# A change to a kernel

A Trainium2 kernel in raw Bass. Each change is traced through the code before it is run; then its result is given, and at the end why.

## The inputs

From the reference program:

~~~python
D_MODEL = 1024
BATCH = 1
SEQ = 512
DEPTH = 1
MEM_LEN = 256
HG_HEADS = 4
HG_KEY_DIM = 128
HG_VAL_DIM = 128
HG_KW = HG_HEADS * HG_KEY_DIM
HG_VW = HG_HEADS * HG_VAL_DIM
HG_CHUNK = 64
ATT_Q_HEADS = 8
ATT_KV_HEADS = 2
ATT_GROUP = ATT_Q_HEADS // ATT_KV_HEADS
ATT_HEAD_DIM = 64
ATT_QW = ATT_Q_HEADS * ATT_HEAD_DIM
ATT_KVW = ATT_KV_HEADS * ATT_HEAD_DIM
WINDOW = 128
ATT_BLOCK = 128
ROPE_THETA = 500000.0
ROT_DIM = ATT_HEAD_DIM // 4
MEM_HEADS = 4
MEM_HEAD_DIM = D_MODEL // MEM_HEADS
D_FF = 2816
CONV_WIDTH = 3
NORM_EPS = 1e-6
IN_SPLITS = (HG_KW, HG_KW, HG_KW, HG_VW, HG_VW, ATT_QW, ATT_KVW, ATT_KVW, D_MODEL, D_MODEL)
IN_COLS = sum(IN_SPLITS)
SPLIT_IDX = [int(c) for c in np.cumsum(IN_SPLITS)[:-1]]
CHUNK = 64
Q_BLOCK = 128
EPS = 1e-6
MLA_HEADS = 8
MLA_NOPE = 64
MLA_ROPE = 32
MLA_V = 64
MLA_Q_RANK = 384
MLA_KV_RANK = 256
ROPE_BASE = 10000.0
MLA_WIDTH = MLA_HEADS * MLA_V
DSA_HEADS = 8
DSA_HEAD_DIM = 64
DSA_WIDTH = DSA_HEADS * DSA_HEAD_DIM
def setup_inputs(seed=0):
    out = dict(first_inputs(seed))
    for name, value in second_inputs(seed + 1).items():
        if name != "x":
            out[name + "_2"] = value
    return out
def setup_inputs(seed=0):
    import zlib
    import numpy as np
    out = dict(_drawn_inputs(seed))
    spreads = {}
    factors = {'norm_mix': 4.625,
     'lower_bounds': 3.299,
     'hg_norm': 6.87,
     'attn_sink': 8.0,
     'norm_mem': 8.0,
     'norm_mem_kv': 8.0,
     'norm_ffn': 3.68,
     'conv_b': 8.0,
     'final_norm': 2.766,
     'norm_g_2': 4.432,
     'g_q_lat_2': 8.0,
     'g_kv_lat_2': 8.0}
    for name, (base, spread) in spreads.items():
        noise = np.random.default_rng([zlib.crc32(name.encode()), seed]).standard_normal(out[name].shape)
        drawn = base * np.exp(spread * noise) if base else spread * noise
        out[name] = __import__('jax').numpy.asarray(drawn.astype(out[name].dtype))
    for name, factor in factors.items():
        out[name] = (out[name] * factor).astype(out[name].dtype)
    return out
~~~

## The kernel

This version passes the check below. Parts that the changes do not touch are left out, as marked.

~~~python
from contextlib import ExitStack
import numpy as np
import concourse.bass as bass
from concourse import mybir
F32, F32R, I32 = mybir.dt.float32, mybir.dt.float32r, mybir.dt.int32
ACT = mybir.ActivationFunctionType
ALU = mybir.AluOpType
AX = mybir.AxisListType
P = 128
S = 512
ST = S // P
D = 1024
# ... lines 13 to 18 left out
HG_HEADS = 4
HG_SCALE = 128 ** -0.5
LEVELS = 7
HALF = P // 2
# ... lines 23 to 28 left out
MEM_HEADS = 4
# ... lines 30 to 37 left out
REL_BUCKETS = 32
REL_MAX = 128
TOEP = 640
BLK = 8
RAW = 4
# ... lines 43 to 53 left out
STREAM = [
# ... lines 55 to 61 left out
    ("k_rope", [1]), ("z_a", [1] * 4), ("uq", [1, 0] * 3), ("ukv_k", [1, 0] * 2), ("ukv_v", [1, 0, 0, 0] * 2),
# ... lines 63 to 67 left out
for _name, _need in STREAM:
    FIRST[_name] = len(ENDS)
    for _k in _need:
        _slots += _k
        ENDS.append(_slots)
SLOTS = -(-_slots // RAW) * RAW
def running(table):
    at, n = {}, 0
    for name, count in table:
        at[name] = n
        n += count
# ... lines 79 to 83 left out
SPLIT, _ = running([("mix", DC), ("rec", 4), ("att", 4), ("merged", DC), ("memory", DC), ("mem", DC),
                    ("mem_out", DC), ("ffn", DC), ("hidden", FC), ("mix2", DC), ("q_lat", 3),
                    ("c_kv", 2), ("y_a", 4), ("y_b", 4), ("merged2", DC)])
NORMS = ["mix", "memory", "mem", "ffn", "final", "mix2", "q_lat", "c_kv", "out"]
CHUNKS = {n: {"q_lat": 3, "c_kv": 2}.get(n, DC) for n in NORMS}
SQUARE, _ = running([(n, CHUNKS[n]) for n in NORMS])
ADDED, _ = running([(n, CHUNKS[n] - 1) for n in NORMS])
TURNED, _ = running([(f"head{h}", 1) for h in range(HG_HEADS)] + [("v_a", 1)] + [(f"mem{h}", 2) for h in range(MEM_HEADS)]
                    + [("w_idx", 1), ("ukv_v", 4), ("v_b", 4)])
SILU, _ = running([("q_r", 4), ("g_r", 4), ("z_a", 4), ("z_b", 4)])
HALF_DONE, _ = running([("rec_mix", DC // 2), ("att_mix", DC // 2), ("uq", 3), ("ukv_k", 2), ("ukv_v", 2),
                        ("a_mix", DC // 2), ("b_mix", DC // 2)])
ROTATE, _ = running([("first", 5), ("second", 3)])
def band(i):
    return max(0, i - 1), min(ST, i + 2)
# ... lines 99 to 108 stand in the diff
for _n in ("mla", "dsa"):
# ... lines 110 to 120 stand in the diff
    return DSA_ITEMS[2 + x // 2] if x % 2 == 0 else (None, 0)
STEP_AT = [32 * i // 12 for i in range(12)]
def mix_steps(x):
# ... lines 124 to 137 stand in the diff
def build(nc, stream, xT, memT, pos, vecs, ident_d, const_r, const_a, const_d, sink_d, relb_d, gvec, x1_d, outT):
    with ExitStack() as ctx:
        def sem(name):
            return ctx.enter_context(nc.semaphore(name))
        top = [1152]
        def place(name, shape, dt=F32, at=None):
            size = 4 * int(np.prod(shape[1:]))
            off = -(-top[0] // 32) * 32 if at is None else at
            assert off + size <= 229344, (name, off + size)
            if at is None:
                top[0] = off + size
            return nc.alloc_sbuf_tensor_at(name, shape, dt, offset=off)
        hT0 = top[0]
# ... lines 151 to 153 left out
        ring = place("ring", [P, RAW, BLK * P])
# ... lines 155 to 159 left out
        sq0 = -(-top[0] // 32) * 32
        sq = place("sq", [P, 2, S])
        sums0 = -(-top[0] // 32) * 32
# ... lines 163 to 168 left out
        stat = place("stat", [P, 4, 8])
        lbs = place("lbs", [P, 64])
        sinks = place("sinks", [P, 8])
# ... lines 172 to 197 left out
        top[0] = gla0
# ... lines 199 to 202 left out
        wx0 = top[0]
# ... lines 204 to 212 left out
        top[0] = OVER
# ... lines 214 to 225 left out
        assert top[0] <= wx0 + 4 * DC * S
        top[0] = OVER
# ... lines 228 to 233 left out
        top[0] = OVER
        cD = place("cD", [P, COLS_D])
        selm = place("selm", [P, 9 * P])
        wtok = place("wtok", [P, ST, IDX_HEADS])
# ... lines 238 to 249 stand in the diff
        ckv = place("ckv", [P, 2, S])
        qlH = place("qlH", [P, 3, S], F32R)
# ... lines 252 to 264 stand in the diff
        kp = place("kp", [P, S])
        ki = place("ki", [P, S])
        kiz = place("kiz", [P, 4, S])
        top[0] = b0
# ... lines 269 to 271 left out
        zb = place("zb", [P, 4, S], at=hT0 + 16 * S)
        top[0] = d0
        toep = place("toep", [P, 4, S])
# ... lines 275 to 281 stand in the diff
        mg2H = place("mg2H", [P, DC, S], F32R, at=late0 + 4 * 8 * S)
        pair = [ctx.enter_context(nc.psum_tensor(f"pair{i}", [P, 2 * S], F32)) for i in range(4)]
        def bank(b):
            return pair[b // 2][:, S * (b % 2):S * (b % 2) + S]
# ... lines 286 to 292 left out
        def c_d(name, a, b):
            return cD[:, AT_D[name] + a:AT_D[name] + b]
# ... lines 295 to 304 left out
        ld_late = [sem(f"ld_late{h}") for h in range(4)]
# ... lines 306 to 309 left out
        dve_own = sem("dve_own")
# ... lines 311 to 320 left out
        kiz_made, kpz_made = sem("kiz_made"), sem("kpz_made")
# ... lines 322 to 325 left out
        a_sc, a_max, a_neg, a_exp, a_prob, a_turn, a_pt, a_pv = (
# ... lines 327 to 333 left out
        def _(sp):
# ... lines 335 to 337 left out
            for r in range(RAW):
                if r == 1:
                    sp.wait_ge(ld_x[-1], 16)
                sp.dma_start(ring[:, r, :], slots[0, r]).then_inc(landed[r], 16)
            with sp.Fori(0, SLOTS // RAW - 1) as n:
                for r in range(RAW):
                    sp.wait_ge(split_done, RAW * n + r + 1)
                    sp.dma_start(ring[:, r, :], slots[n + 1, r]).then_inc(landed[r], 16)
        @block.gpsimd
        def _(pool):
# ... lines 348 to 350 left out
            def split(r, turn_, n, used):
# ... lines 352 to 355 left out
                pool.tensor_scalar(wH[:, r % SPL, :], ring[:, r, :], 1.0, 0.0, ALU.mult, ALU.add).then_inc(high_done, 1)
# ... lines 357 to 365 left out
        def _(pe):
            mm = nc.tensor.matmul
# ... lines 368 to 374 left out
            def norm_sum(name, width=S):
# ... lines 376 to 378 left out
                mm(bank(7)[:, :width], ones[:, :], sums[:, :width], start=True, stop=True).then_inc(sum_done, 1)
# ... lines 380 to 433 left out
            def rotate(name, n, src, raw, perm, at=None):
# ... lines 435 to 442 left out
                mm(out, perm, src, start=True, stop=True).then_inc(rot_done, 1)
# ... lines 444 to 458 left out
            def recurrence(beside):
# ... lines 460 to 495 left out
                def tile_scores(h, i):
# ... lines 497 to 506 left out
                    mm(pair[3][:, P * LEVELS:], kfb[:, cs], qT[:, h, cs], start=True, stop=True).then_inc(sc_done, 1)
# ... lines 508 to 539 left out
                beside(0, 0)
                for h in range(HG_HEADS):
# ... lines 542 to 545 left out
                    beside(h, 1)
                    tile_decays(h, 2)
                    tile_scores(h, 1)
                    if more:
                        beside(h, 2)
# ... lines 551 to 558 left out
                    else:
                        beside(h, 3 if more else 2)
# ... lines 561 to 565 left out
                    if not more:
                        beside(h, 3)
                    if more:
                        tile_decays(h + 1, 0)
                    beside(h, 4)
                    if more:
                        beside(h + 1, 0)
# ... lines 573 to 589 stand in the diff
                    pe.wait_ge(a_prob, u + 1)
                    if x >= 2:
                        pe.wait_ge(a_pt, u - 1)
                    for t in range(b - a):
# ... lines 594 to 624 stand in the diff
                    return
                half = k % 4 - 2
                out = open_bank(FIRST[stage] + k)
# ... lines 628 to 633 left out
            def head_rows(h):
                return slice(64 * (h % 2), 64 * (h % 2) + 64)
# ... lines 636 to 642 left out
            def head_beside(h, j):
                if h + 2 < HG_HEADS:
                    head_step(h + 2, j)
                elif h + 2 == HG_HEADS and j < 4:
                    project("q_a", j, 1, n_parts)
                elif h + 1 == HG_HEADS:
                    if j == 1:
                        project("k_a", 0, 1, n_parts)
                    if j < 2:
                        for c in (2 * j, 2 * j + 1):
                            rotate("first", c, qa[:, c, :], FIRST["q_a"] + c, c_a("perm", 0, P), q_turn(c))
                    elif j == 2:
                        project("v_a", 0, 1, n_parts)
                    elif j == 3:
                        turn_chunk("v_a", 0, 1, TURNED["v_a"])
                        rotate("first", 4, ka[:, :], FIRST["k_a"], c_a("perm", 0, P), FIRST["k_turn"])
                    elif j == 4:
# ... lines 660 to 663 left out
            mm(bank(3), ones[:, :], kk[:, 0, HG_HEADS - 1, :], start=True, stop=True).then_inc(o_sum, 1)
            project("g_rest", 1, 2, n_parts)
            rec, att = parts(recH, recL, 4), parts(attH, attL, 4)
# ... lines 667 to 670 left out
            def window_terms(h, i, keys):
                rows = slice(64 * (h // 4), 64 * (h // 4) + 64)
                return [(qa[rows, h % 4, P * i:P * i + P], ka[rows, keys])]
            def window_value(h, t, bk):
                rows = slice(64 * (h // 4), 64 * (h // 4) + 64)
# ... lines 676 to 698 left out
            pe.wait_ge(nl_made, SPLIT["memory"] + DC)
# ... lines 700 to 723 left out
            mm(bank(6), ones[:, :], sums2[:, :], start=True, stop=True).then_inc(sum_done, 1)
            pe.wait_ge(ld_d, 32)
            rows = slice(0, REL_BUCKETS)
            mm(bank(4)[0:8, :], relb[:, :], c_d("onehot", 0, S)[rows, :], start=True, stop=True)
            mm(bank(5)[0:8, :TOEP - S], relb[:, :], c_d("onehot", S, TOEP)[rows, :], start=True, stop=True).then_inc(gv_done, 1)
# ... lines 729 to 741 left out
            for n in range(3 * IDX_HEADS):
# ... lines 743 to 747 left out
                mm(bank(2 + n % 2)[:, :P * (i + 1)], qi[:, h // 4, P * i:P * i + P], kiz[:, h % 4, :P * (i + 1)],
                   start=True, stop=True).then_inc(t_sc, 1)
            pe.wait_ge(t_relu, 3 * IDX_HEADS)
            rotate("second", 0, kp[:, :], FIRST["k_rope"], c_d("perm", 0, P))
            ql, ck = parts(qlH, qlL, 3), parts(ckH, ckL, 2)
            pe.wait_ge(nl_made, SPLIT["c_kv"] + 2)
            halves("uq", lambda s: 2 * s, 3, 3, ql)
            halves("ukv_k", lambda s: 2 * s, 2, 2, ck)
            for c in range(2):
                rotate("second", 1 + c, qp[:, c, :], FIRST["uq"] + 4 + c, c_d("perm", 0, P))
            def dsa_product(stage, j):
                if stage == "v_b":
                    values(stage, j)
                elif stage is not None:
                    project(stage, j, 1, n_parts)
# ... lines 763 to 765 left out
            halves("ukv_v", lambda s: 4 * s, 2, 2, ck, turn_pair)
            for item in DSA_ITEMS[:2]:
                dsa_product(*item)
# ... lines 769 to 780 stand in the diff
            mix_step("a_mix", 1, ya)
            pe.wait_ge(phase, 3 * n_phase[0])
            def dsa_terms(h, i, keys):
                return [(qb[head_rows(h), h // 2, P * i:P * i + P], kb[head_rows(h), h // 2, keys])]
            attention("dsa", dsa_terms, lambda h, t, bk: (vB[:, t, 64 * h:64 * h + 64], head_rows(h)), dx, dPT,
# ... lines 786 to 793 left out
        def _(act):
            A = nc.scalar.activation
# ... lines 796 to 800 left out
            def product(stage, c):
                g = FIRST[stage] + c
                per = {"uq": 2, "ukv_k": 2, "ukv_v": 4}.get(stage)
                if per is not None and c % per == 0:
                    act.wait_ge(half_done, HALF_DONE[stage] + c // per + 1)
# ... lines 806 to 808 left out
            def copy_out(stage, c, dst, cols=None, scale=1.0):
                b, free = product(stage, c)
                A(dst, b if cols is None else cols(b), ACT.Copy, scale=scale).then_inc(free, 1)
            def squares(name, x, ready, width=S, chunks=None):
                for c in range(CHUNKS[name]) if chunks is None else chunks:
# ... lines 814 to 820 left out
                    A(sq[:, a % 2, :width] if c else sums[:, :width], x[:, c, :], ACT.Square).then_inc(sq_made, 1)
            def deviation(name, width=S):
# ... lines 823 to 826 left out
                A(std[:, :width], bank(7)[:, :width], ACT.Sqrt, scale=1.0 / (P * CHUNKS[name]), bias=EPS).then_inc(std_made, 1)
# ... lines 828 to 841 left out
            def high(name, c, dst, width=S):
                k = SPLIT[name] + c
                act.wait_ge(nt_made, k + 1)
                A(dst, nt[:, k % 2, :width], ACT.Copy).then_inc(nh_made, 1)
# ... lines 846 to 848 left out
            def sigmoids(stage, chunks):
                for c in chunks:
                    b, _ = product(stage, c)
# ... lines 852 to 854 left out
                    A(sgb[:, y % 2, :], b, ACT.Sigmoid).then_inc(sg_made, 1)
            def head_out(h, j):
                stage = f"head{h}"
                if j < 2:
                    b, free = product(stage, j)
                    A(kk[:, j, h, :], b, ACT.Sigmoid).then_inc(free, 1)
                elif j == 2:
                    b, _ = product(stage, j)
                    if h:
                        out_of_bank(act, FIRST[f"head{h - 1}"] + 2)
                    A(sgb[:, h % 2, :], b, ACT.Sigmoid).then_inc(sg_made, 1)
# ... lines 866 to 869 left out
            def recurrence(beside):
                two = [x[:, :].rearrange("p (b t) -> p b t", b=2) for x in pair]
                def logs(h):
                    act.wait_ge(f_made, h + 1)
                    A(lf[:, :, :], lf[:, :, :], ACT.Ln).then_inc(lf_made, 1)
                def logs_high(h):
                    act.wait_ge(lf_turned, h + 1)
                    A(lftH[:, :, :, :].rearrange("p d t k -> p (d t k)"), pair[1][:, :], ACT.Copy).then_inc(lh_made, 1)
# ... lines 878 to 906 left out
                A(sinA[:, :], sinA[:, :], ACT.Sin).then_inc(tables, 1)
                act.wait_ge(angle_c, 1)
                A(cosA[:, :], cosA[:, :], ACT.Sin, bias=float(np.pi / 2)).then_inc(tables, 1)
                beside(0, 0)
                for h in range(HG_HEADS):
# ... lines 912 to 914 left out
                    beside(h, 1)
# ... lines 916 to 919 left out
                    beside(h, 2)
# ... lines 921 to 923 left out
                    beside(h, 3)
                    if more:
                        decays(n + UNITS + 1, LQ)
                    beside(h, 4)
                    if more:
                        beside(h + 1, 0)
                    if not more:
                        act.wait_ge(o_sum, 1)
                        A(kk[:, 1, 0, :], bank(3), ACT.Sqrt, scale=1.0 / P, bias=EPS)
                        A(kk[:, 1, 1:h, :], two[2], ACT.Sqrt, scale=1.0 / P, bias=EPS).then_inc(o_std, 1)
                    act.wait_ge(o_done, h + 1)
                    A(kk[:, 0, h, :], bank(2), ACT.Square).then_inc(o_sq, 1)
                    A(qT[:, h, :], bank(2), ACT.Copy).then_inc(o_out, 1)
            def last_deviation():
                act.wait_ge(o_sum, 2)
# ... lines 939 to 968 stand in the diff
                            high(kind["out"], c, dst[:, c, :])
            def mix_out(stage, k, sg, before=None):
                if k % 4 < 2:
                    c, ring = 2 * (k // 4) + k % 4, sg.shape[1]
                    y = 4 * (c // 2) + 2 + c % 2
                    if c >= ring:
                        out_of_bank(act, FIRST[stage] + y - 2 * ring)
                    elif before is not None:
                        out_of_bank(act, FIRST[before] + y + 2 * (DC - ring))
                    bk, free = product(stage, k)
                    A(sg[:, c % ring, :], bk, ACT.Sigmoid).then_inc(free, 1)
            def merge(stage, sg, dst, name, before, beside=lambda p: None):
                for k in range(16):
                    mix_out(stage, k, sg, before)
                    if k % 4 == 1:
                        beside(k // 4)
# ... lines 985 to 998 left out
            act.dma_start(sinks[:, :], sink_d.partition_broadcast(P)).then_inc(ld_a, 16)
# ... lines 1000 to 1002 left out
            A(lbs[:, 16:32], lbs[:, 16:32], ACT.Exp).then_inc(lb_exp, 1)
# ... lines 1004 to 1019 left out
            for c in range(4):
# ... lines 1021 to 1025 left out
                A(gs[:, c, :], gr[:, c, :], ACT.Sigmoid).then_inc(sg_made, 1)
# ... lines 1027 to 1029 left out
            attention("window", wx, wPT, attH, sink=True,
                      beside=lambda x: [mix_out("rec_mix", k, sgA) for k in mix_steps(x)])
            barrier()
            act.dma_start(memx[:, :, :], memT).then_inc(ld_mem, 16)
            merge("att_mix", sgA, mgH, "merged", "rec_mix",
                  lambda p: squares("memory", memx, lambda c: act.wait_ge(ld_mem, 16), MEM, (2 * p, 2 * p + 1)))
# ... lines 1036 to 1038 left out
            def mem_out(h, j):
# ... lines 1040 to 1069 left out
            for j in range(FC):
# ... lines 1071 to 1073 left out
                A(sgb[:, j % 2, :], cv[:, j % 2, :], ACT.Sigmoid).then_inc(fsg_made, 1)
# ... lines 1075 to 1077 left out
            for c in range(DC):
                for n, total in ((0, sums), (1, sums2)):
# ... lines 1080 to 1089 left out
                    A(sq[:, a % 2, :] if c else total[:, :], hT[:, c, :], ACT.Square).then_inc(sq_made, 1)
# ... lines 1091 to 1093 left out
            A(std[:, :], sums2[:, :], ACT.Sqrt, scale=1.0 / D, bias=EPS * EPS).then_inc(std_made, 1)
            act.wait_ge(r_made, NORMS.index("final") + 1)
            A(std[:, :], bank(7), ACT.Sqrt, scale=1.0 / D, bias=EPS).then_inc(std_made, 1)
# ... lines 1097 to 1105 left out
            A(gv[:, :S], bank(4)[0:8, :], ACT.Copy).then_inc(gv_out, 1)
            A(gv[:, S:], bank(5)[0:8, :TOEP - S], ACT.Copy).then_inc(gv_out, 1)
# ... lines 1108 to 1122 left out
            for n in range(3 * IDX_HEADS):
# ... lines 1124 to 1129 left out
                A(rl[:, n % 2, :w], bank(2 + n % 2)[:, :w], ACT.Relu, scale=IDX_SCALE).then_inc(t_relu, 1)
            for c in range(6):
                copy_out("uq", c, qn[:, c, :] if c < 4 else qp[:, c - 4, :])
            for c in range(4):
                copy_out("ukv_k", c, kn[:, c, :])
# ... lines 1135 to 1142 left out
            act.dma_start(gvec, gv[:, None, :].broadcast_to([8, P, TOEP])).then_inc(st_gvec, 16)
            def dsa_copy(stage, j):
                if stage in ("q_b", "k_b"):
                    copy_out(stage, j, (qb if stage == "q_b" else kb)[:, j, :])
                elif stage == "v_b":
                    value_out(stage, j, vB)
                elif stage == "z_b":
                    sigmoids(stage, [j])
            for item in DSA_ITEMS[:2]:
                dsa_copy(*item)
            attention("mla", dx, dPT, yaH, beside=lambda x: dsa_copy(*dsa_item(x)))
            for item in DSA_ITEMS[-2:]:
                dsa_copy(*item)
            barrier()
            act.wait_ge(st_gvec, 16)
            def load_bias(h, done):
                act.dma_start(toep[:, h % 4, :], bass.AP(gvec.tensor, h * P * TOEP + P - 1, [[TOEP - 1, P], [1, S]])).then_inc(done, 16)
            for h in range(4):
                load_bias(h, ld_toep)
# ... lines 1162 to 1170 stand in the diff
            barrier()
            act.dma_start(hT[:, :, :], x1_d).then_inc(ld_x1, 16)
            merge("b_mix", sgD, mg2H, "merged2", "a_mix")
            norm("out", hT, residual("out2"))
# ... lines 1175 to 1179 left out
        def _(dve):
# ... lines 1181 to 1239 left out
            def rotate(name, n, x, cos, sin, at=None):
# ... lines 1241 to 1245 left out
                V.tensor_tensor(sgb[:, m % 2, :], partners, sin, ALU.mult).then_inc(read, 1)
# ... lines 1247 to 1276 left out
            def recurrence():
# ... lines 1278 to 1282 left out
                def keys(h):
# ... lines 1284 to 1299 left out
                def tile(h, i):
# ... lines 1301 to 1305 left out
                    for l in range(LEVELS):
# ... lines 1307 to 1309 left out
                        ls, xs = slice(HALF * l, HALF * l + HALF), slice(P * l, P * l + P)
# ... lines 1311 to 1352 left out
                for h in range(HG_HEADS):
# ... lines 1354 to 1377 left out
                    else:
                        rotate("first", 4, ka[:, :], cosA[:, :], sinA[:, :], FIRST["k_turn"])
# ... lines 1380 to 1398 left out
                                                   op0=ALU.mult, op1=ALU.add))
                        src = out
                    V.tensor_scalar(out[:, :], out[:, :], lo, hi, ALU.max, ALU.min).then_inc(done, 1)
# ... lines 1402 to 1409 stand in the diff
                    w, st = P * (b - a), stat[:, u % 4, :]
                    dve.wait_ge(a_sc, u + 1)
                    if x >= 4:
                        dve.wait_ge(a_turn, u - 3)
                    sx, src, by = x_buf[:, u % 4, :w], bank(2 + u % 2)[:, :w], scale
                    if bias is not None:
                        own(V.scalar_tensor_tensor(out=sx, in0=src, scalar=scale, in1=bias(h, i),
                                                   op0=ALU.mult, op1=ALU.add))
                        src, by = sx, 1.0
                    V.tensor_tensor_reduce(out=sx, in0=src, in1=mask(i), scale=by, scalar=LOWEST, op0=ALU.add,
                                           op1=ALU.max, accum_out=st[:, 0:1]).then_inc(a_max, 1)
                    dve.wait_ge(a_max, u + 1)
                    if sink:
                        V.tensor_scalar(st[:, 1:2], st[:, 0:1], sinks[:, h:h + 1], -1.0, ALU.max, ALU.mult).then_inc(a_neg, 1)
                    else:
                        V.tensor_scalar(st[:, 1:2], st[:, 0:1], -1.0, None, ALU.mult).then_inc(a_neg, 1)
                def normalise(x):
                    (h, i), u = units[x], u0 + x
                    a, b = kind["keys"](i)
                    px, st = x_buf[:, u % 4, :P * (b - a)], stat[:, u % 4, :]
                    dve.wait_ge(a_exp, u + 1)
                    total = st[:, 2:3]
                    if sink:
                        own(V.tensor_tensor(st[:, 4:5], st[:, 2:3], st[:, 3:4], ALU.add))
# ... lines 1434 to 1459 stand in the diff
            def mix_pair(stage, p, sg, use):
                for c in (2 * p, 2 * p + 1):
                    out_of_bank(dve, FIRST[stage] + 4 * p + c % 2)
# ... lines 1463 to 1472 left out
            def merge(stage, sg, mt, add, name, hi, lo, beside=lambda p: None):
# ... lines 1474 to 1480 left out
                for p in range(DC // 2):
                    beside(p)
# ... lines 1483 to 1508 left out
            attention("window", wx, ATT_SCALE, band_mask, attH, attL, sink=True,
                      beside=lambda x: [first_branch("rec_mix", p, sgA, mtA) for p in mix_pairs(x)])
# ... lines 1511 to 1589 left out
            for g in range(4):
                V.tensor_scalar(kiz[:, g, :], ki[:, :], c_d("group", g, g + 1), None, ALU.mult).then_inc(kiz_made, 1)
# ... lines 1592 to 1602 left out
            for n in range(3 * IDX_HEADS):
# ... lines 1604 to 1611 left out
                V.scalar_tensor_tensor(out=acc, in0=rl[:, n % 2, :w], scalar=wtok[:, i, h:h + 1],
                                       in1=acc if h else c_d("causal", S - w, S),
                                       op0=ALU.mult, op1=ALU.add).then_inc(t_acc, 1)
            dve.wait_ge(t_acc, 3 * IDX_HEADS)
            def top_keys(i, rnd):
# ... lines 1617 to 1619 left out
                if rnd == TOPK // 8 - 1:
                    own(V.tensor_scalar(acc, acc, 0.9 * TAKEN, NEG, ALU.is_gt, ALU.mult))
            for c in (2, 3):
# ... lines 1623 to 1630 stand in the diff
                rotate("second", 1 + c, qp[:, c, :], c_d("cos", 0, S), c_d("sin", 0, S))
            for r in range(TOPK // 8 // 2, TOPK // 8):
                top_keys(1, r)
            barrier()
            def causal_mask(i):
                return c_d("causal", S - P * (i + 1), S)
# ... lines 1637 to 1639 left out
            def mla_beside(x):
                top_keys(2 + x // 16, x % 16)
                dsa_gate(*dsa_item(x))
            attention("mla", dx, MLA_SCALE, causal_mask, yaH, yaL, gate=za, beside=mla_beside)
            for item in DSA_ITEMS[-2:]:
                dsa_gate(*item)
# ... lines 1646 to 1651 left out
            def head_bias(h, i):
                if h >= 4 and i == 0:
                    dve.wait_ge(ld_late[h - 4], 16)
                return toep[:, h % 4, S - P * (i + 1):]
            attention("dsa", dx, ATT_SCALE, top_mask, ybH, ybL, gate=zb, bias=head_bias,
                      beside=lambda x: [first_branch("a_mix", p, sgD, mtD) for p in mix_pairs(x)])
            first_branch("a_mix", 3, sgD, mtD)
            barrier()
            merge("b_mix", sgD, mtD, addD, "merged2", mg2H, mg2L)
# ... lines 1661 to 1665 left out
def level_constants():
# ... lines 1667 to 1686 left out
    out["level"] = masks.reshape(P, -1)
    return out
def rotary_partners(group, half):
    m = np.zeros((P, P), np.float32)
    for g in range(0, P, group):
# ... lines 1692 to 1695 left out
def constants_a():
    c = level_constants()
    c["perm"] = rotary_partners(64, ROT_HALF)
    q, k = np.arange(P)[:, None], np.arange(3 * P)[None, :] - P
    c["band"] = np.where(np.abs(q - k) <= 128, 0.0, NEG)
    c["all"] = np.ones((P, P))
    return [np.concatenate([np.asarray(c[n], np.float32) for n, _ in table], 1) for table in (CONST_R, CONST_A)]
def constants_d():
    c = {"perm": rotary_partners(32, 16)}
    freqs = np.float32(10000.0) ** (-np.arange(16, dtype=np.float32) / np.float32(16))
    angle = np.arange(S, dtype=np.float32)[None, :] * freqs[np.arange(P) % 16][:, None]
    c["cos"], c["sin"] = np.cos(angle), np.sin(angle)
    q, k = np.arange(P)[:, None], np.arange(S)[None, :] - (S - P)
    c["causal"] = np.where((k < 0) | (k // 64 <= q // 64), 0.0, NEG)
    rel = np.arange(TOEP) - (S - 1)
# ... lines 1711 to 1713 left out
    far = np.minimum(exact + far.astype(np.float32).astype(np.int32), nb - 1)
    bucket = (rel > 0) * nb + np.where(n < exact, n, far)
    onehot = np.zeros((P, TOEP), np.float32)
# ... lines 1717 to 1722 stand in the diff
    x = w.reshape(k // P, P, n // P, P).transpose(2, 1, 0, 3).reshape(n // P, P, k)
    if pad_to is not None:
        x = np.concatenate([x, np.zeros((n // P, P, pad_to - k), w.dtype)], 2)
    return x
def wide(w):
    return np.concatenate([w, np.zeros((w.shape[0], P - w.shape[1]), w.dtype)], 1)
def weight_stream(a):
    SLOT = BLK * P
    def per_slot(x, count):
        n, p, k = x.shape
        x = x.reshape(n // count, count, p, k).transpose(0, 2, 1, 3).reshape(n // count, p, count * k)
        return np.concatenate([x, np.zeros((n // count, p, SLOT - count * k), x.dtype)], 2)
    def mixed(gate, branch):
        g, y = blocks(gate), blocks(branch)
        g = g.reshape(DC // 2, 2, P, SLOT)
        y = y.reshape(DC // 2, 2, P, SLOT // 2).transpose(0, 2, 1, 3).reshape(DC // 2, 1, P, SLOT)
        return np.concatenate([g, y], 1).reshape(-1, P, SLOT)
# ... lines 1740 to 1742 left out
    q_a = q_a.reshape(D, 2, 4, 64).transpose(0, 2, 1, 3).reshape(D, 512)
    br_att = a["w_br_att"][0].reshape(2, 4, 64, D).transpose(1, 0, 2, 3).reshape(512, D)
    mem_k, mem_v = np.split(a["w_mem_kv"][0], 2, 1)
    up, gate = (blocks(x) for x in np.split(a["w_up"][0], 2, 1))
    w2 = a["w_in_2"][0]
# ... lines 1748 to 1754 stand in the diff
        "g_first": blocks(g_r[:, :P]), "g_rest": blocks(g_r[:, P:]),
        "q_a": blocks(q_a), "k_a": blocks(k_a), "v_a": blocks(v_a),
        "rec_mix": mixed(gate_r, a["w_br_rec"][0]), "att_mix": mixed(gate_a, br_att),
        "mix_out": blocks(a["w_mix_out"][0]),
        "mem_o": blocks(a["w_mem_o"][0]),
        "up": np.stack([gate, up], 1).reshape(-1, P, SLOT),
        "down": blocks(a["w_down"][0], 3 * SLOT).reshape(DC, P, 3, SLOT).transpose(0, 2, 1, 3).reshape(-1, P, SLOT),
        "q_idx": blocks(q_idx), "k_idx": blocks(np.tile(k_idx, (1, 4))), "w_idx": blocks(wide(w_idx)),
        "q_lat": blocks(q_lat), "c_kv": blocks(c_kv), "k_rope": blocks(np.tile(k_rope, (1, 4))),
        "uq": per_slot(blocks(uq), 2), "ukv_k": per_slot(blocks(ukv_k), 2), "ukv_v": per_slot(blocks(ukv_v), 2),
# ... lines 1765 to 1767 left out
    for h in range(HG_HEADS):
        cs = slice(P * h, P * h + P)
        parts[f"head{h}"] = np.concatenate([blocks(w[:, cs]) for w in (fz_f, fz_b, q_r, i_r)], 0)
    for h in range(MEM_HEADS):
        cs = slice(256 * h, 256 * h + 256)
        parts[f"mem{h}"] = np.concatenate([blocks(w[:, cs]) for w in (mem_k, mem_v, a["w_mem_q"][0])], 0)
    out = [parts[name] for name, need in STREAM if sum(need)]
    n = sum(len(x) for x in out)
    return np.concatenate(out + [np.zeros((SLOTS - n, P, SLOT), np.float32)], 0)
def columns(x):
    return np.asarray(x).reshape(-1, P).T
def feature_vectors(a):
    inv = np.zeros((P, 1), np.float32)
    freq = (1.0 / (np.float32(ROPE_THETA) ** (np.arange(0, 16, 2, dtype=np.float32) / np.float32(16)))).astype(np.float32)
# ... lines 1782 to 1784 left out
    conv = a["conv_w"][0].reshape(3, FC, P).transpose(2, 1, 0).reshape(P, 3 * FC)
    lower = a["lower_bounds"].reshape(2, 2, HG_HEADS, P).transpose(3, 0, 1, 2).reshape(P, 16)
    named = {n: columns(a[n]) for n, _ in [("norm_mix", 0), ("norm_mem", 0), ("norm_mem_kv", 0), ("norm_ffn", 0),
                                            ("final_norm", 0), ("norm_g_2", 0), ("final_g_2", 0), ("g_q_lat_2", 0),
                                            ("g_kv_lat_2", 0), ("hg_norm", 0), ("conv_b", 0)]}
    named.update(conv_w=conv, lower=lower, inv_freq=inv)
    return np.concatenate([named[n] for n in VEC], 1)
# ... lines 1792 to 1815 left out
~~~

## The check

Each version is built for the chip and then run in the instruction-level simulator with its race detector on. The run must end, and the outputs must be finite and agree with the reference within bounds. A version can fail by a data race, a semaphore race, a deadlock, NaN or inf, wrong values, a read of memory that it has not written, or a refusal by the build. The simulator fills memory that was never written with NaN and refuses most reads of bytes that still belong to an earlier tile. The race detector takes semaphore waits and drains, with what follows from them, as order. Queue order serves between TensorE's matmuls and transposes, except in the row-tile case below; on another engine it does not order a compute instruction's write after an earlier compute instruction's read, whatever the distance. It also counts as data races, when nothing orders them, two engines on one PSUM bank and 32-partition quadrant, reads included; two matmuls from different row tiles of one tiling mode into one bank and quadrant; and two Pool instructions in which different Q7 cores both read or both write the same 16 partitions, the cores being counted from each operand's start partition. A wait on an engine's compute instruction covers its earlier compute instructions. Most reads of SBUF or PSUM bytes last written under another tensor's name are refused, padding included.

## Change 1, to the kernel above

~~~diff
--- before.py
+++ after.py
@@ -99,10 +99,10 @@
 def causal(i):
     return 0, i + 1
 KINDS = {
-    "window": dict(heads=[0, 4, 1, 5, 2, 6, 3, 7], keys=band, per_round=8, banks=1, out="att"),
-    "memory": dict(heads=list(range(MEM_HEADS)), keys=lambda i: (0, 2), per_round=4, banks=2, out="mem_out"),
-    "mla": dict(heads=list(range(8)), keys=causal, per_round=8, banks=1, out="y_a"),
-    "dsa": dict(heads=list(range(8)), keys=causal, per_round=8, banks=1, out="y_b"),
+    "window": dict(heads=[0, 4, 1, 5, 2, 6, 3, 7], keys=band, per_round=8, banks=1, out="att", group=2),
+    "memory": dict(heads=list(range(MEM_HEADS)), keys=lambda i: (0, 2), per_round=4, banks=2, out="mem_out", group=1),
+    "mla": dict(heads=list(range(8)), keys=causal, per_round=8, banks=1, out="y_a", group=2),
+    "dsa": dict(heads=list(range(8)), keys=causal, per_round=8, banks=1, out="y_b", group=2),
 }
 KINDS["window"]["serves"] = [(1, slice(0, S)), (0, slice(0, 2 * P)), (2, slice(P, S)), (3, slice(2 * P, S))]
 KINDS["memory"]["serves"] = [(0, slice(0, S)), (1, slice(0, S))]
@@ -110,11 +110,12 @@
     KINDS[_n]["serves"] = [(t, slice(P * t, S)) for t in range(ST)]
 _u = 0
 for _k in KINDS.values():
-    _k["units"] = [(h, i) for h in _k["heads"] for i in range(ST)]
+    _g = _k["group"]
+    _k["units"] = [(_k["heads"][j + w], i) for j in range(0, len(_k["heads"]), _g) for i in range(ST) for w in range(_g)]
+    _k["place"] = [j + w for j in range(0, len(_k["heads"]), _g) for i in range(ST) for w in range(_g)]
     _k["first"], _k["first_head"] = _u, _u // ST
     _u += len(_k["units"])
-for _n, _k in KINDS.items():
-    _k["ring"] = 2 if _n in ("window", "memory") else 1
+    _k["lags"] = (3, 5, 7) if _g == 1 else (1, 2, 3)
 DSA_ITEMS = [("q_b", c) for c in range(4)] + [("k_b", c) for c in range(4)] + [("v_b", j) for j in range(8)] + [
     ("z_b", c) for c in range(4)]
 def dsa_item(x):
@@ -124,14 +125,14 @@
     return [2 + STEP_AT.index(x)] if x in STEP_AT else []
 def mix_pairs(x):
     return [k // 4 for k in mix_steps(x) if k % 4 == 3]
-NORM_LAG, TURN_LAG, PV_LAG, OUT_LAG = 1, 3, 5, 7
+NORM_LAG = 1
 VEC, VEC_COLS = running([
     ("norm_mix", 8), ("norm_mem", 8), ("norm_mem_kv", 8), ("norm_ffn", 8), ("final_norm", 8),
     ("norm_g_2", 8), ("final_g_2", 8), ("g_q_lat_2", 3), ("g_kv_lat_2", 2), ("hg_norm", 4),
     ("conv_w", 3 * FC), ("conv_b", FC), ("lower", 16), ("inv_freq", 1)])
 CONST_R = [("Qf", LQ), ("Qb", LQ), ("Kf", LQ), ("Kb", LQ), ("Pf", P), ("Uf", P), ("Pb", P), ("Ub", P), ("all", P)]
 CONST_A = [("level", 8 * P), ("perm", P), ("band", 3 * P)]
-CONST_D = [("perm", P), ("cos", S), ("sin", S), ("causal", S), ("onehot", TOEP), ("group", 4)]
+CONST_D = [("perm", P), ("cos", S), ("sin", S), ("causal", S), ("onehot", TOEP), ("group", 4), ("parity", 2)]
 AT_R, COLS_R = running(CONST_R)
 AT_A, COLS_A = running(CONST_A)
 AT_D, COLS_D = running(CONST_D)
@@ -238,12 +239,13 @@
         gv = place("gv", [8, TOEP])
         relb = place("relb", [REL_BUCKETS, 8])
         best = place("best", [P, 8])
+        rl0 = -(-top[0] // 32) * 32
         rl = place("rl", [P, 2, S])
         late0 = top[0]
         yaH = place("yaH", [P, 4, S], F32R)
         yaL = place("yaL", [P, 4, S], F32R)
         dx = place("dx", [P, 4, S])
-        dPT = place("dPT", [P, 1, ST, S])
+        dPT = place("dPT", [P, 2, ST, S])
         d0 = top[0]
         top[0] = late0
         qlat = place("qlat", [P, 3, S])
@@ -252,13 +254,13 @@
         qlL = place("qlL", [P, 3, S], F32R)
         ckH = place("ckH", [P, 2, S], F32R)
         ckL = place("ckL", [P, 2, S], F32R)
-        qi = place("qi", [P, 2, S], at=d0 + 4 * (4 + 2 + 4 + 4 + 4 + 4 + 6) * S)
+        qi = place("qi", [P, 2, S], at=d0 + 4 * (4 + 2 + 4 + 2 + 4 + 4 + 6) * S)
         assert top[0] <= d0
         top[0] = d0
         qn = place("qn", [P, 4, S])
         qp = place("qp", [P, 2, S])
         kn = place("kn", [P, 4, S])
-        kpz = place("kpz", [P, 4, S])
+        kpz = place("kpz", [P, 2, S])
         vA = place("vA", [P, ST, S])
         za = place("za", [P, 4, S])
         b0 = top[0]
@@ -275,7 +277,7 @@
         ybH = place("ybH", [P, 4, S], F32R)
         ybL = place("ybL", [P, 4, S], F32R)
         mtD = place("mtD", [P, DC, S])
-        sgD = place("sgD", [P, 2, S])
+        sgD = place("sgD", [P, 2, S], at=rl0)
         assert top[0] <= b0
         addD = place("addD", [P, 2, S], at=d0)
         mg2L = place("mg2L", [P, DC, S], F32R, at=b0)
@@ -573,17 +575,23 @@
                     output(h)
             def attention(name, terms, value, probs, turned, beside=lambda x: None, after=lambda: None):
                 kind = KINDS[name]
-                units, u0, n = kind["units"], kind["first"], len(kind["units"])
+                units, u0, n, group = kind["units"], kind["first"], len(kind["units"]), kind["group"]
                 per, banks, k0 = kind["per_round"], kind["banks"], SPLIT[kind["out"]]
-                def scores(x):
-                    (h, i), u = units[x], u0 + x
-                    a, b = kind["keys"](i)
-                    if x >= 2:
-                        pe.wait_ge(a_max, u - 1)
-                    pairs = terms(h, i, slice(P * a, P * b))
-                    for t, (w, m) in enumerate(pairs):
-                        last = mm(bank(2 + u % 2)[:, :P * (b - a)], w, m, start=t == 0, stop=t == len(pairs) - 1)
-                    last.then_inc(a_sc, 1)
+                turn_lag, pv_lag, _ = kind["lags"]
+                def scores(s):
+                    xs = range(group * s, group * s + group)
+                    if xs[-1] >= 2:
+                        pe.wait_ge(a_max, u0 + xs[-1] - 1)
+                    tiles = []
+                    for x in xs:
+                        a, b = kind["keys"](units[x][1])
+                        tiles.append((bank(2 + (u0 + x) % 2)[:, :P * (b - a)], terms(*units[x], slice(P * a, P * b))))
+                    count = len(tiles[0][1])
+                    for t in range(count):
+                        for out, pairs in tiles:
+                            last = mm(out, *pairs[t], start=t == 0, stop=t == count - 1)
+                            if t == count - 1:
+                                last.then_inc(a_sc, 1)
                 def turn_probs(x):
                     (h, i), u = units[x], u0 + x
                     a, b = kind["keys"](i)
@@ -594,31 +602,34 @@
                         cs = slice(P * t, P * t + P)
                         last = nc.tensor.transpose(bank(4 + u % 2)[:, cs], probs[:, u % 4, cs], ident[:, :])
                     last.then_inc(a_turn, 1)
-                def weigh(j):
-                    h = kind["heads"][j]
-                    rnd = ST * j // per
-                    pe.wait_ge(a_pt, u0 + ST * (j + 1))
+                def weigh(js):
+                    rnd = ST * js[0] // per
+                    pe.wait_ge(a_pt, u0 + ST * (js[-1] + 1))
                     ahead = 2 if banks == 1 else 1
-                    if ST * j % per == 0 and rnd >= ahead:
+                    if ST * js[0] % per == 0 and rnd >= ahead:
                         pe.wait_ge(nt_made, k0 + banks * (rnd - ahead + 1))
                     for bk in range(banks):
                         out = bank(6 + (rnd % 2 if banks == 1 else bk))
                         for n_t, (t, qs) in enumerate(kind["serves"]):
-                            w, rows = value(h, t, bk)
-                            last = mm(out[rows, qs], w, turned[:, j % kind["ring"], t, qs], start=n_t == 0,
-                                      stop=n_t == len(kind["serves"]) - 1)
-                    last.then_inc(a_pv, 1)
-                for x in range(n + PV_LAG):
-                    if x < n:
-                        scores(x)
-                        beside(x)
-                    elif x == n:
+                            for j in js:
+                                w, rows = value(kind["heads"][j], t, bk)
+                                last = mm(out[rows, qs], w, turned[:, j % 2, t, qs], start=n_t == 0,
+                                          stop=n_t == len(kind["serves"]) - 1)
+                    last.then_inc(a_pv, len(js))
+                steps = n // group
+                for s in range(steps + pv_lag):
+                    if s < steps:
+                        scores(s)
+                        for x in range(group * s, group * s + group):
+                            beside(x)
+                    elif s == steps:
                         after()
-                    if 0 <= x - TURN_LAG < n:
-                        turn_probs(x - TURN_LAG)
-                    y = x - PV_LAG
+                    y = group * (s - pv_lag) + group - 1
                     if y >= 0 and units[y][1] == ST - 1:
-                        weigh(y // ST)
+                        weigh(kind["place"][y + 1 - group:y + 1])
+                    if 0 <= s - turn_lag < steps:
+                        for x in range(group * (s - turn_lag), group * (s - turn_lag) + group):
+                            turn_probs(x)
             def mix_step(stage, k, branch):
                 if k % 4 < 2:
                     project(stage, k, 1, n_parts)
@@ -769,12 +780,11 @@
             barrier()
             def mla_terms(h, i, keys):
                 qs = slice(P * i, P * i + P)
-                return [(qn[head_rows(h), h // 2, qs], kn[head_rows(h), h // 2, keys]),
-                        (qp[:, h // 4, qs], kpz[:, h % 4, keys])]
+                rows = head_rows(h)
+                return [(qn[rows, h // 2, qs], kn[rows, h // 2, keys]),
+                        (qp[rows, h // 4, qs], kpz[rows, h // 2 % 2, keys])]
             attention("mla", mla_terms, lambda h, t, bk: (vA[:, t, 64 * h:64 * h + 64], head_rows(h)), dx, dPT,
-                      lambda x: dsa_product(*dsa_item(x)))
-            for item in DSA_ITEMS[-2:]:
-                dsa_product(*item)
+                      lambda x: dsa_product(*dsa_item(x)), lambda: [dsa_product(*item) for item in DSA_ITEMS[-2:]])
             ya, yb = parts(yaH, yaL, 4), parts(ybH, ybL, 4)
             past_phase()
             mix_step("a_mix", 0, ya)
@@ -939,30 +949,37 @@
                 A(kk[:, 1, HG_HEADS - 1, :], bank(3), ACT.Sqrt, scale=1.0 / P, bias=EPS).then_inc(o_std, 1)
             def attention(name, probs, turned, dst, sink=False, beside=lambda x: None):
                 kind = KINDS[name]
-                units, u0, n = kind["units"], kind["first"], len(kind["units"])
+                units, u0, n, group = kind["units"], kind["first"], len(kind["units"]), kind["group"]
                 per, banks = kind["per_round"], kind["banks"]
-                for x in range(n + OUT_LAG + 2):
-                    if x < n:
-                        (h, i), u = units[x], u0 + x
-                        a, b = kind["keys"](i)
-                        st = stat[:, u % 4, :]
-                        act.wait_ge(a_neg, u + 1)
-                        if sink:
-                            A(st[:, 3:4], sinks[:, h:h + 1], ACT.Exp, bias=st[:, 1:2])
-                        px = probs[:, u % 4, :P * (b - a)]
-                        A(px, px, ACT.Exp, bias=st[:, 1:2], accum_out=st[:, 2:3]).then_inc(a_exp, 1)
-                        beside(x)
-                    y = x - TURN_LAG
-                    if 0 <= y < n:
-                        (h, i), u = units[y], u0 + y
-                        a, b = kind["keys"](i)
-                        act.wait_ge(a_turn, u + 1)
-                        j = y // ST
-                        if i == 0 and j >= kind["ring"]:
-                            act.wait_ge(a_pv, kind["first_head"] + j - kind["ring"] + 1)
-                        A(turned[:, j % kind["ring"], a:b, P * i:P * i + P],
-                          bank(4 + u % 2)[:, :P * (b - a)].rearrange("p (t q) -> p t q", q=P), ACT.Copy).then_inc(a_pt, 1)
-                    y = x - OUT_LAG - 1
+                turn_lag, _, out_lag = kind["lags"]
+                def exponents(x):
+                    (h, i), u = units[x], u0 + x
+                    a, b = kind["keys"](i)
+                    st = stat[:, u % 4, :]
+                    act.wait_ge(a_neg, u + 1)
+                    if sink:
+                        A(st[:, 3:4], sinks[:, h:h + 1], ACT.Exp, bias=st[:, 1:2])
+                    px = probs[:, u % 4, :P * (b - a)]
+                    A(px, px, ACT.Exp, bias=st[:, 1:2], accum_out=st[:, 2:3]).then_inc(a_exp, 1)
+                def turned_probs(x):
+                    (h, i), u, j = units[x], u0 + x, kind["place"][x]
+                    a, b = kind["keys"](i)
+                    act.wait_ge(a_turn, u + 1)
+                    if i == 0 and j >= 2:
+                        act.wait_ge(a_pv, kind["first_head"] + j - j % group - (2 - group))
+                    A(turned[:, j % 2, a:b, P * i:P * i + P],
+                      bank(4 + u % 2)[:, :P * (b - a)].rearrange("p (t q) -> p t q", q=P), ACT.Copy).then_inc(a_pt, 1)
+                steps = n // group
+                for s in range(steps + out_lag + 2):
+                    if s < steps:
+                        for x in range(group * s, group * s + group):
+                            exponents(x)
+                        for x in range(group * s, group * s + group):
+                            beside(x)
+                    if 0 <= s - turn_lag < steps:
+                        for x in range(group * (s - turn_lag), group * (s - turn_lag) + group):
+                            turned_probs(x)
+                    y = group * (s - out_lag - 1) + group - 1
                     if 0 <= y < n and y % per == per - 1:
                         for bk in range(banks):
                             c = (y // per) * banks + bk
@@ -1162,9 +1179,9 @@
             mix_out("a_mix", 0, sgD)
             mix_out("a_mix", 1, sgD)
             def dsa_beside(x):
-                h = x // ST
-                if x % ST == ST - 1 and h < 4:
-                    load_bias(h + 4, ld_late[h])
+                if x % 8 == 7 and x < 16:
+                    for h in (x // 4 - 1, x // 4):
+                        load_bias(h + 4, ld_late[h])
                 for k in mix_steps(x):
                     mix_out("a_mix", k, sgD)
             attention("dsa", dx, dPT, ybH, beside=dsa_beside)
@@ -1402,8 +1419,9 @@
             def attention(name, x_buf, scale, mask, hi, lo, bias=None, sink=False, gate=None,
                           beside=lambda x: None):
                 kind = KINDS[name]
-                units, u0, n = kind["units"], kind["first"], len(kind["units"])
+                units, u0, n, group = kind["units"], kind["first"], len(kind["units"]), kind["group"]
                 per, banks = kind["per_round"], kind["banks"]
+                out_lag = kind["lags"][2]
                 def row_max(x):
                     (h, i), u = units[x], u0 + x
                     a, b = kind["keys"](i)
@@ -1434,26 +1452,30 @@
                         total = st[:, 4:5]
                     own(V.reciprocal(st[:, 5:6], total))
                     V.tensor_scalar(px, px, st[:, 5:6], None, ALU.mult).then_inc(a_prob, 1)
-                for x in range(n + OUT_LAG + 3):
-                    if x < n:
-                        row_max(x)
-                    if 0 <= x - NORM_LAG < n:
-                        normalise(x - NORM_LAG)
-                    if x < n:
-                        beside(x)
-                    y = x - OUT_LAG
+                steps = n // group
+                for s in range(steps + out_lag + 3):
+                    if s < steps:
+                        for x in range(group * s, group * s + group):
+                            row_max(x)
+                    if 0 <= s - NORM_LAG < steps:
+                        for x in range(group * (s - NORM_LAG), group * (s - NORM_LAG) + group):
+                            normalise(x)
+                    if s < steps:
+                        for x in range(group * s, group * s + group):
+                            beside(x)
+                    y = group * (s - out_lag) + group - 1
                     if 0 <= y < n and y % per == per - 1:
                         rnd = y // per
                         for bk in range(banks):
                             c = rnd * banks + bk
                             out = open_split(kind["out"], c)
-                            dve.wait_ge(a_pv, kind["first_head"] + y // ST + 1)
+                            dve.wait_ge(a_pv, kind["first_head"] + (y + 1) // ST)
                             src = bank(6 + (rnd % 2 if banks == 1 else bk))
                             if gate is None:
                                 V.tensor_copy(out, src).then_inc(nt_made, 1)
                             else:
                                 V.tensor_tensor(out, src, gate[:, c, :], ALU.mult).then_inc(nt_made, 1)
-                    y = x - OUT_LAG - 2
+                    y = group * (s - out_lag - 2) + group - 1
                     if 0 <= y < n and y % per == per - 1:
                         for bk in range(banks):
                             low(kind["out"], (y // per) * banks + bk, hi, lo)
@@ -1623,8 +1645,8 @@
                 out_of_bank(dve, FIRST["z_a"] + c)
             rotate("second", 0, kp[:, :], c_d("cos", 0, S), c_d("sin", 0, S))
             dve.wait_ge(rotated, ROTATE["second"] + 1)
-            for g in range(4):
-                V.tensor_scalar(kpz[:, g, :], kp[:, :], c_d("group", g, g + 1), None, ALU.mult).then_inc(kpz_made, 1)
+            for g in range(2):
+                V.tensor_scalar(kpz[:, g, :], kp[:, :], c_d("parity", g, g + 1), None, ALU.mult).then_inc(kpz_made, 1)
             for r in range(TOPK // 8 // 2):
                 top_keys(1, r)
             for c in range(2):
@@ -1717,6 +1739,7 @@
     onehot[bucket, np.arange(TOEP)] = 1.0
     c["onehot"] = onehot
     c["group"] = np.arange(P)[:, None] // 32 == np.arange(4)[None, :]
+    c["parity"] = np.arange(P)[:, None] // 32 % 2 == np.arange(2)[None, :]
     return np.concatenate([np.asarray(c[n], np.float32) for n, _ in CONST_D], 1)
 def blocks(w, pad_to=None):
     k, n = w.shape
@@ -1748,7 +1771,7 @@
     cuts = np.cumsum([384, 256, 32, 512, 512, 512, 512, 512, 256, 32, 8, 1024])
     q_lat, c_kv, k_rope, z_a, q_b, k_b, v_b, z_b, q_idx, k_idx, w_idx, gate_a2, gate_b2 = np.split(w2, cuts, 1)
     uq = a["w_uq_2"][0].reshape(384, 8, 96)
-    uq = np.concatenate([uq[:, :, :64].reshape(384, 512), uq[:, :, 64:].reshape(384, 256)], 1)
+    uq = np.concatenate([uq[:, :, :64].reshape(384, 512), uq[:, [0, 2, 1, 3, 4, 6, 5, 7], 64:].reshape(384, 256)], 1)
     ukv = a["w_ukv_2"][0].reshape(256, 8, 128)
     ukv_k, ukv_v = ukv[:, :, :64].reshape(256, 512), ukv[:, :, 64:].reshape(256, 512)
     parts = {
~~~

### Trace

1. The hunks in order.
- `KINDS` gains `group`; `units` interleaves head pairs; `place` and `lags` are new, `ring` goes.
- `CONST_D` gains `parity`, two columns.
- `rl0`; `dPT` doubles to two slots; `qi` moves; `kpz` shrinks from 4 to 2 chunks; `sgD` moves onto `rl`.
- PE attention: paired scores (banks 2, 3), paired weigh (banks 6, 7), `a_pv` raised by `len(js)`, weigh ahead of `turn_probs`.
- `mla_terms` uses 64-row operands; the last two DSA products move into `after`.
- ACT attention, `dsa_beside` loads, DVE attention: the same grouping.
- `kpz` maker, the `parity` constant, a permutation of the `uq` rope columns.

2. Units. For mla `_g`=2: x=0..7 are (0,0),(1,0),(0,1),(1,1)...(1,3), with `place` 0,1,0,1... Unit 8 is (2,0). Memory keeps one head at a time. Firsts are 0, 32, 48, 80, all even, so the first head of a pair always lands in bank 2 and the second in bank 3. This agrees with `first_head = _u // ST`.

3. Rope layout. The columns are ordered 0,2,1,3, so partitions 0-31 hold head 0, 32-63 head 2, 64-95 head 1, 96-127 head 3. `kpz` slot 0 keeps partitions with `//32 % 2 == 0`. Head 1 takes rows 64-127 and slot `1//2%2`=0: partitions 64-95, its own. Head 2 takes rows 0-63, slot 1: 32-63. Head 7: chunk 1, rows 64-127, slot 1: 96-127, where order 4,6,5,7 puts 7. `k_rope` is tiled four times and rotation works in groups of 32, so the products are the same.

4. Score banks and row tiles. Do the two concurrent matmuls share a bank? Outputs are `bank(2 + (u0 + x) % 2)`, with terms issued 2,3,2,3. Bank 2 sees rows 0-63 only and bank 3 rows 64-127 only, in window (`h // 4`), mla and dsa alike. Each bank holds one open group, so `start` clears no other group's bits. Step s waits `a_max >= u0+2s`, meaning every earlier unit has been read. At s=0 there is no wait, as before for x<2. Closed.

5. Weigh. For js=[0,1], `wait_ge(a_pt, u0+8)` covers the first eight units, exactly this pair. Outputs are rows 0-63 and 64-127 of bank 6: disjoint quadrants, full 128-row contraction, so different column tiles, which the Trainium skill's PSUM page allows in one bank. Its zero region is per quadrant, so each head's `start` leaves the other alone. Rounds are `ST*js[0]//8`=0,1,2,3. Round 2 waits `nt_made >= k0+1`, the evacuation of bank 6.

6. `a_pv` rises by 2 on one matmul. The Trainium skill's overview says compute semaphores increment by 1. Is this refused? No printed builder line checks the amount, so a small doubt stays. As values, DVE waits `first_head+(y+1)//ST`: y=7 gives +2, y=31 gives +8. ACT for j=2 and 3 waits +2; j=6 and 7 wait +6. For memory `j-0-1` equals the old `j-2+1`. Every target is reachable.

7. Loop order, mla step 5. PE: scores of units 10,11; besides; weigh [0,1] (y=7); turns of units 8,9. ACT step 5: exponents 10,11, then copies of units 8,9, whose `i == 0` wait needs that weigh. The weigh needs the copies of units 6,7, made in ACT step 4 after PE's step 4 turns. No circle. Had the weigh followed the turns, the turn of unit 10 at step 6 would still come later.
DVE `row_max(10)` waits `a_turn` for unit 6 (PE step 4); `row_max(11)` for unit 7. PE turns of 8,9 wait `a_prob` from DVE step 5, which follows row maxima whose scores PE issued first. First trip: step 0 only scores, maxima, exponents; step 1 turns 0,1.
Last: n=32, steps=16. Turns of 30,31 at s=16, last weigh at s=17 (loop to 17). DVE output at s=18, ACT `high` at 19, DVE `low` at 20, loop to 21. All within range.

8. Buffers. `x_buf` and `stat` have four slots, two pairs in flight. `row_max(2s)` rewrites the slot of 2s-4 after `a_turn`, which follows that unit's `a_prob`. `turned[:, j % 2]` holds both heads of the pair, and ACT's `a_pv` wait protects both from the next pair. Turn banks 4 and 5: unit x waits `a_pt >= u-1`, so x-2 is copied.

9. Memory, lags 3,5,7. Weigh of j at PE step 4j+8 waits copies of unit 4j+3, turned at PE step 4j+6 and copied by ACT at the same lag. ACT unit 4j arrives at step 4j+3; the weigh of j-2 is PE step 4j. Closed.

10. Side work. `STEP_AT` = 0,2,5,8,10,13,16,18,21,24,26,29, at most one per step pair, so the k order stays. DSA items come at even x, one per step. Items 18 and 19 go into `after` at s=16, before PE's last turns. Their earlier neighbours 16 and 17 are drained in ACT and DVE steps 14 and 15, ahead of anything PE step 16 must supply. `open_bank` is left out, so its bank cycle is not read here; with two banks no circle appears. The weight order is unchanged.

11. Bias loads. ACT at x=7 loads heads 4,5 into `toep` slots 0,1. It has passed `a_neg` for unit 7, which follows all DVE reads of heads 0,1. x=15 gives h=2,3, heads 6,7. DVE waits `ld_late[0]` and `[1]` at units 16,17. Closed.

12. Layout. `d0` section: 4+2+4+2+4+4 = 20 chunks to `b0`; `qi` sits at b0+6 chunks, clear of `kp`, `ki`, `kiz`. The overlay `toep` 4 + `ybH` 4 + `ybL` 4 + `mtD` 8 = 20, exactly at `b0`. `mg2H` covers `dx` and half of `dPT`, written after the dsa barrier. `d0` rises 8192 and `b0` falls back 4096, so the tail grows 4096 bytes; `cD` grows 8 bytes inside its 32-byte rounding. The full total cannot be formed, since `OVER` is left out.

13. `sgD` on `rl`: both are `[P, 2, S]`. `rl` is last read in the index loop, before the pre-mla barrier; `sgD` is first written by ACT after the post-mla barrier, and DVE reads what ACT's Sigmoid wrote. Closed.

14. `kpz_made` now reaches 2 instead of 4. Does a wait for 4 remain? No printed line waits on it, and PE's read of `kpz` follows `barrier()`. `c_d("parity", ...)` is filled with the rest of `cD`.

15. Forecast. No fault is established. The riskiest new access is the pair of row-tiled score matmuls, closed by the distinct banks of `2 + (u0 + x) % 2`. What remains uncertain is the increment of 2 and the unseen space total, both build matters. A pass is expected.

Verdict before the run: it passes the check (chance of passing: 77 in 100).

### Result

The version passed the check. It also gave the right result on a Trainium2 chip.

## Why change 1 passed

A near version failed with a data race:

~~~text
RaceCondition: Single-core race (core 0)
READ(toep_153) without proper synchronization with prior op WRITE(toep_153) that updates ld_late0 to 16, but this READ only waited on ld_late0 >= 0. The prior op is SDMA packets on HWDGE queue of Activation (qActDynamicHW) engines 0,1,2,3,4,5,6,7,8,9,10,11,12,13,14,15 (#15 on engine 0).
Prior Instruction I-9215 : ACT DMACopy out=[dt.float32@toep_153_set:[[2048, 128], [1, 512]]] in=[dt.float32@gvec_set+327807:[[639, 128], [1, 512]]] queue=qActDynamicHW mode=Copy oob_is_err=True cce_op=AluOpType.bypass single_packet=False ant_dge_precooked=True  update:S[ld_late0]+=16
[cut]
~~~

From that version to this one:

~~~diff
--- before.py
+++ after.py
@@ -785,7 +785,5 @@
                         (qp[rows, h // 4, qs], kpz[rows, h // 2 % 2, keys])]
             attention("mla", mla_terms, lambda h, t, bk: (vA[:, t, 64 * h:64 * h + 64], head_rows(h)), dx, dPT,
-                      lambda x: dsa_product(*dsa_item(x)))
-            for item in DSA_ITEMS[-2:]:
-                dsa_product(*item)
+                      lambda x: dsa_product(*dsa_item(x)), lambda: [dsa_product(*item) for item in DSA_ITEMS[-2:]])
             ya, yb = parts(yaH, yaL, 4), parts(ybH, ybL, 4)
             past_phase()
@@ -1182,7 +1180,7 @@
             mix_out("a_mix", 1, sgD)
             def dsa_beside(x):
-                h = x // ST
-                if x % ST == ST - 1 and h < 4:
-                    load_bias(h + 4, ld_late[h])
+                if x % 8 == 7 and x < 16:
+                    for h in (x // 4 - 1, x // 4):
+                        load_bias(h + 4, ld_late[h])
                 for k in mix_steps(x):
                     mix_out("a_mix", k, sgD)
~~~

`toep` has four slots, indexed `h % 4`, so head 4 reuses head 0's. Pairing spreads head 0 over units 0, 2, 4, 6 and head 1 over 1, 3, 5, 7. Slots 0 and 1 are therefore both free only after unit 7. The line that keeps this right is `if x % 8 == 7 and x < 16:` with `for h in (x // 4 - 1, x // 4):`. At x=7 it loads heads 4 and 5; at x=15, heads 6 and 7. ACT runs `dsa_beside(7)` after `act.wait_ge(a_neg, u + 1)` for unit 7, and DVE raises `a_neg` there only after waiting `a_max` of the same unit, past every bias read of heads 0 and 1.

The near version kept `if x % ST == ST - 1 and h < 4:`, so x=3 loads head 4 into slot 0. The message's source offset 327807 is 4·128·640 + 127, head 4, and its semaphore is `ld_late0`. The reader waited for 0, as `head_bias` does for heads below 4. The printed part of the message does not say which unit's read it is; likely it is head 0's at unit 4 (units 4 and 6 both still read slot 0). By the code, x=11 would do the same to head 2 (units 12 and 14, not run). The deciding rule, that semaphore waits and drains, with what follows from them, count as order, comes from the check; the message shows a pair without such order.

The trace in hindsight. The forecast was right, and step 11 decided it: it named the x=7 and x=15 loads and the `a_neg` order that the near run lacks. Step 15 ranked the row-tiled score matmuls as riskiest instead.

One step is false. Step 7: "step 0 only scores, maxima, exponents"; PE, ACT and DVE also call `beside(0)` and `beside(1)` in step 0.

The recounted lags, `a_pv` targets, 20-chunk sections and offsets hold.

The result settles two doubts: the increment `len(js)`=2 builds and gave right results on the chip, although the skill's overview says compute semaphores increment by 1; and the space total fits. Step 10's "with two banks no circle appears" and step 14's `kpz_made` rested partly on left-out lines.

To carry over. When attention units are reordered so that heads interleave, recompute the last read of every per-head buffer slot and check that each reload of it is issued after that unit, not after the old head boundary.
